# A change to a kernel

A Trainium2 kernel in Tile. Each change is traced through the code before it is run; then its result is given, and at the end why.

## The inputs

From the reference program:

~~~python
D_MODEL = 1024
BATCH = 1
SEQ = 1024
DEPTH = 2
DEC_BATCH = 8
DEC_SEQ = 8
PAST_LEN = 8192
PAGE_SIZE = 128
N_MIXERS = 2
N_CONV_LAYERS = (DEPTH + 1) // 2
N_GDN_LAYERS = DEPTH // 2
D_CONV = D_MODEL
CONV_A_WIDTH = 3
GDN_HEADS = 8
GDN_DK = 128
GDN_DV = 128
GDN_QK = GDN_HEADS * GDN_DK
GDN_VW = GDN_HEADS * GDN_DV
GDN_CONV_CH = 2 * GDN_QK + GDN_VW
GDN_CONV_WIDTH = 4
GDN_IN = GDN_CONV_CH + GDN_VW + 2 * GDN_HEADS
GDN_CHUNK = 64
ALPHA = (2 * DEPTH) ** 0.25
BETA_INIT = (8 * DEPTH) ** -0.25
LN_EPS = 1e-5
NORM_EPS = 1e-6
kernel_name = 'hybrid_shortconv_gdn_adaln_deepnorm_step'
_drawn_inputs = setup_inputs
def setup_inputs(seed: int = 0) -> dict:
    key = jax.random.key(seed)
    ks = jax.random.split(key, 24)
    nrm = lambda k, s, sc: jax.random.normal(k, s, jnp.float32) * sc
    dt = jnp.exp(jax.random.uniform(ks[18], (N_GDN_LAYERS, GDN_HEADS), jnp.float32, np.log(1e-3), np.log(1e-1)))
    return {
        'x_prompt': nrm(ks[0], (BATCH, SEQ, D_MODEL), 1.0),
        'x_sample': nrm(ks[1], (DEC_BATCH, DEC_SEQ, D_MODEL), 1.0),
        'state_conv_a': nrm(ks[2], (N_CONV_LAYERS, DEC_BATCH, CONV_A_WIDTH - 1, D_CONV), 0.5),
        'state_conv_b': nrm(ks[3], (N_GDN_LAYERS, DEC_BATCH, GDN_CONV_WIDTH - 1, GDN_CONV_CH), 1.0),
        'state_ssm_b': nrm(ks[4], (N_GDN_LAYERS, DEC_BATCH, GDN_HEADS, GDN_DK, GDN_DV), 0.1),
        'c_prompt': nrm(ks[5], (BATCH, D_MODEL), 1.0),
        'c_sample': nrm(ks[6], (DEC_BATCH, D_MODEL), 1.0),
        'w_mod': nrm(ks[7], (DEPTH, D_MODEL, 3 * D_MODEL), 0.5 * D_MODEL ** -0.5),
        'b_mod': nrm(ks[8], (DEPTH, 3 * D_MODEL), 0.01),
        'ln_g': 1.0 + nrm(ks[9], (DEPTH, D_MODEL), 0.02),
        'ln_b': nrm(ks[10], (DEPTH, D_MODEL), 0.02),
        'wa_in': nrm(ks[11], (N_CONV_LAYERS, D_MODEL, 4 * D_CONV), D_MODEL ** -0.5),
        'wa_conv': nrm(ks[12], (N_CONV_LAYERS, CONV_A_WIDTH, D_CONV), CONV_A_WIDTH ** -0.5),
        'wa_out': nrm(ks[13], (N_CONV_LAYERS, D_CONV, D_MODEL), BETA_INIT * D_CONV ** -0.5),
        'wb_in': nrm(ks[14], (N_GDN_LAYERS, D_MODEL, GDN_IN), D_MODEL ** -0.5),
        'wb_conv': nrm(ks[15], (N_GDN_LAYERS, GDN_CONV_WIDTH, GDN_CONV_CH), GDN_CONV_WIDTH ** -0.5),
        'wb_a_log': jnp.log(jax.random.uniform(ks[16], (N_GDN_LAYERS, GDN_HEADS), jnp.float32, 1.0, 16.0)),
        'wb_dt_bias': dt + jnp.log(-jnp.expm1(-dt)),
        'wb_norm': 1.0 + nrm(ks[17], (N_GDN_LAYERS, GDN_DV), 0.02),
        'wb_out': nrm(ks[19], (N_GDN_LAYERS, GDN_VW, D_MODEL), BETA_INIT * GDN_VW ** -0.5),
    }
def setup_inputs(seed=0):
    import zlib
    import numpy as np
    out = dict(_drawn_inputs(seed))
    spreads = {}
    factors = {'state_conv_a': 3.93, 'b_mod': 2.715, 'wb_norm': 8.0}
    for name, (base, spread) in spreads.items():
        noise = np.random.default_rng([zlib.crc32(name.encode()), seed]).standard_normal(out[name].shape)
        drawn = base * np.exp(spread * noise) if base else spread * noise
        out[name] = __import__('jax').numpy.asarray(drawn.astype(out[name].dtype))
    for name, factor in factors.items():
        out[name] = (out[name] * factor).astype(out[name].dtype)
    return out
~~~

## The kernel

This version passes the check below. Parts that the changes do not touch are left out, as marked.

~~~python
from contextlib import ExitStack
import concourse.bass as bass
import concourse.tile as tile
from concourse import mybir
from concourse._compat import with_exitstack
F32 = mybir.dt.float32
F32R = mybir.dt.float32r
F16 = mybir.dt.float16
BF16 = mybir.dt.bfloat16
I32 = mybir.dt.int32
AF = mybir.ActivationFunctionType
ALU = mybir.AluOpType
PSUM = bass.MemoryType.PSUM
DRAM = bass.MemoryType.DRAM
P = 128
D = 1024
KT = 8
SEQ = 1024
NB = 8
TS = 8
NS = NB * TS
NT = SEQ + NS
H = 8
ALPHA = 4.0 ** 0.25
LN_EPS = 1e-5
NORM_EPS = 1e-6
GROUPS = ((0, 384), (384, 384), (768, 320))
NEG = -1e30
SC = 1024.0
MARK = None
NPRE = 5
FINE = 2
LAT = 1.2
LATS = 2.0
QKV = 4.0
PHASE = 12.0
DOUBLE = ("qg", "vt", "kt", "att")
LEVELS = (2, 4, 8, 16, 32, 64)
CONSTS = {
    "cons": (("ident", P), ("lev", 64 * len(LEVELS)), ("bsel", NB)),
    "cong": (("tri", P), ("btri", P), ("bones", P), ("ones", P), ("lmask", P), ("lmasks", P), ("m1", P), ("strict", P)),
    "conm": (("sel", 16), ("selp", P), ("sels", NS)),
}
def const_width(group):
    return sum(w for _, w in CONSTS[group])
def const_view(t, name):
    for group in CONSTS.values():
        off = 0
        for n, w in group:
            if n == name:
                return t[:, off:off + w]
            off += w
    raise KeyError(name)
class Clocked:
    def __init__(self, engine):
        self.engine, self.now = engine, 0.0
    def count(self, out, rhs):
        n = 1
        for w in out.shape[1:]:
            n *= w
        self.now += n * (2 if rhs.dtype == F32 else 1) / 2400.0 + 0.002
    def matmul(self, out, lhsT, rhs, **kw):
        self.count(out, rhs)
        self.engine.matmul(out, lhsT=lhsT, rhs=rhs, **kw)
    def transpose(self, out, in_, identity):
        self.count(out, in_)
        self.engine.transpose(out=out, in_=in_, identity=identity)
def bc(ap, axis, shape):
    return ap.unsqueeze(axis).broadcast_to(shape)
@with_exitstack
def tile_trunk(ctx, tc, I, O):
    nc = tc.nc
    V, A, G, T, SY = nc.vector, nc.scalar, nc.gpsimd, Clocked(nc.tensor), nc.sync
    cst = ctx.enter_context(tc.tile_pool(name="cst", bufs=1))
    wpool = ctx.enter_context(tc.tile_pool(name="wpool", bufs=2))
    dram = ctx.enter_context(tc.tile_pool(name="dram", bufs=1, space=DRAM))
    uctx = ctx.enter_context(ExitStack())
    upool = uctx.enter_context(tc.tile_pool(name="upool", bufs=1))
    cons = cst.tile([P, const_width("cons")], F32, name="cons")
# ... lines 80 to 82 left out
    id16 = cst.tile([P, P], F16, name="id16")
    idsc = cst.tile([P, P], F16, name="idsc")
    m1 = cst.tile([P, P], F16, name="m1")
    strict = cst.tile([P, P], F16, name="strict")
    d_y = [dram.tile([KT, P, NT], F32, name=f"d_y{l}") for l in range(2)]
    d_x1 = dram.tile([NT, D], F32, name="d_x1")
    d_gate = dram.tile([2, P, D], F32, name="d_gate")
    d_rows = dram.tile([2, 68, P], F32, name="d_rows")
    d_L = dram.tile([17, P, 4 * P], F32, name="d_L")
    d_o = dram.tile([KT, P, NT], F32, name="d_o")
    sh = [cst.tile([P, KT, 9], F32, name=f"sh{l}") for l in range(2)]
    sc = [cst.tile([P, KT, 9], F32, name=f"sc{l}") for l in range(2)]
    bm = cst.tile([P, 2, 24], F32, name="bm")
    lng = cst.tile([P, KT], F32, name="lng")
    lnb = cst.tile([P, KT], F32, name="lnb")
    wac = cst.tile([P, KT, 3], F32, name="wac")
    wbc = cst.tile([P, 24, 4], F32, name="wbc")
    nrm = cst.tile([P, 1], F32, name="nrm")
    uh = [upool.tile([P, KT, w], F32R, name=f"uh{g}") for g, (_, w) in enumerate(GROUPS)]
    ul = [upool.tile([P, KT, w], F32R, name=f"ul{g}") for g, (_, w) in enumerate(GROUPS)]
    def split(hi, lo, src):
        A.activation(hi, src, AF.Copy)
        V.tensor_tensor(lo, src, hi.bitcast(F32), ALU.subtract)
    def load_w(src, m=P):
        wr = wpool.tile([P, KT, P], F32, name="wr", bufs=1)
        wh = wpool.tile([P, KT, P], F32R, name="wh")
        wl = wpool.tile([P, KT, P], F32R, name="wl")
        SY.dma_start(wr[:, :, :m], src)
        split(wh[:, :, :m], wl[:, :, :m], wr[:, :, :m])
        return wh, wl
    def mm_k(ps, wh, wl, g, k, m=P):
        w = GROUPS[g][1]
        s, e = k == 0, k == KT - 1
        T.matmul(ps[:m, :w], lhsT=wh[:, k, :m], rhs=uh[g][:, k, :], start=s, stop=False)
        T.matmul(ps[:m, :w], lhsT=wh[:, k, :m], rhs=ul[g][:, k, :], start=False, stop=False)
        T.matmul(ps[:m, :w], lhsT=wl[:, k, :m], rhs=uh[g][:, k, :], start=False, stop=e)
    def unit(pool, wh, wl, g, m=P):
        ps = pool.tile([P, 512], F32, name="g")
        for k in range(KT):
            mm_k(ps, wh, wl, g, k, m)
        return ps
    def unit_parts(ps, wh, wl, g):
        for k in range(KT):
            mm_k(ps, wh, wl, g, k)
            if k % FINE == FINE - 1 and k < KT - 1:
                yield
    def rsqrt(pool, x, n, tag, rows=P):
        y = pool.tile([P, n], F32, name=tag + "y")[:rows]
        t = pool.tile([P, n], F32, name=tag + "t")[:rows]
        V.tensor_scalar(t.bitcast(I32), x.bitcast(I32), 1, None, ALU.logical_shift_right)
        V.tensor_scalar(y.bitcast(I32), t.bitcast(I32), -1, 0x5f3759df, ALU.mult, ALU.add)
        for _ in range(3):
            V.tensor_tensor(t, y, x, ALU.mult)
            V.scalar_tensor_tensor(t, t, -0.5, y, ALU.mult, ALU.mult)
            V.scalar_tensor_tensor(y, t, 1.5, y, ALU.add, ALU.mult)
        return y
    def load_wo(l, k, pool):
        wr = wpool.tile([P, KT, P], F32, name="wr", bufs=1).rearrange("p a b -> p (a b)")
        woh = pool.tile([P, D], F32R, name="woh%d" % k)
        wol = pool.tile([P, D], F32R, name="wol%d" % k)
        SY.dma_start(wr, I["wo"][l, k])
        split(woh, wol, wr)
        return woh, wol
    def out_proj(l, wk, po, wo, gP, gS, finish, nb, ln_in=None):
        ys, pss, xts = {}, {}, {}
        def rows(t):
            return (P if t < KT else NS), t * P
        def load_x(t):
            n, o = rows(t)
            xt = xts[t] = wk.tile([P, D], F32, name="xt", bufs=3 if l else 2)
            src = (I["x_p"][o:o + n] if t < KT else I["x_s"]) if l == 0 else d_x1[o:o + n]
            SY.dma_start(xt[:n], src)
            if l == 1:
                G.tensor_tensor(xt[:n], xt[:n], ln_in[0][:n], ALU.mult)
                G.tensor_tensor(xt[:n], xt[:n], ln_in[1][:n], ALU.add)
        def load_y(t, hf):
            n, o = rows(t)
            yr = wk.tile([P, 4, P], F32, name="yr", bufs=3)
            yh = wk.tile([P, 4, P], F32R, name="yh", bufs=nb)
            yl = wk.tile([P, 4, P], F32R, name="yl", bufs=nb)
            SY.dma_start(yr[:, :, :n], d_y[l][4 * hf:4 * hf + 4, :, o:o + n].rearrange("k p t -> p k t"))
            split(yh[:, :, :n], yl[:, :, :n], yr[:, :, :n])
            ys[t, hf] = yh, yl
        def mm(t, hf, nhs=(0, 1)):
            n, o = rows(t)
            if t not in pss:
                pss[t] = po.tile([P, 2, 512], F32, name="po")
            yh, yl = ys[t, hf]
            for q in range(4):
                k = 4 * hf + q
                for lhs, w, a, b in ((yh, 0, True, False), (yh, 1, False, False), (yl, 0, False, True)):
                    for nh in nhs:
                        T.matmul(pss[t][:n, nh], lhsT=lhs[:, q, :n], rhs=wo[k][w][:, 512 * nh:512 * nh + 512],
                                 start=(k == 0 and a), stop=(k == KT - 1 and b))
        def norm(t):
# ... lines 178 to 180 left out
            st = wk.tile([P, 2, 6], F32, name="st", bufs=2)
            mv = wk.tile([P, 2], F32, name="mv", bufs=2)
            ve = wk.tile([P, 1], F32, name="ve", bufs=2)
            nm = wk.tile([P, 1], F32, name="nm", bufs=2)
            for nh in range(2):
                c = slice(512 * nh, 512 * nh + 512)
                tmp = wk.tile([P, 512], F32, name="tmp", bufs=2)
# ... lines 188 to 222 left out
    with ExitStack() as actx:
        ast = actx.enter_context(tc.tile_pool(name="ast", bufs=1))
        gateP = ast.tile([P, D], F32, name="gateP")
        gateS = ast.tile([P, D], F32, name="gateS")
        sA = ExitStack()
        aw = sA.enter_context(tc.tile_pool(name="aw", bufs=2))
        pa = sA.enter_context(tc.tile_pool(name="pa", bufs=6, space=PSUM))
        st_a = aw.tile([P, KT, NB, 2], F32, name="st_a", bufs=1)
        cap = aw.tile([P, KT, 2], F32, name="cap", bufs=1)
        cas = aw.tile([P, KT, NB, 2], F32, name="cas", bufs=1)
        sM = ExitStack()
        mp = sM.enter_context(tc.tile_pool(name="mod", bufs=2, side="right"))
        pm = sM.enter_context(tc.tile_pool(name="pm", bufs=1, space=PSUM))
        cT = mp.tile([P, KT, 9], F32, name="cT", bufs=1)
        csT = mp.tile([P, KT, 32], F32, name="csT", bufs=1)
# ... lines 238 to 241 left out
        conm = mp.tile([P, const_width("conm")], F32, name="conm", bufs=1)
# ... lines 243 to 246 left out
        def mod_part(l, j):
            ps = pm.tile([P, 512], F32, name="mps")
            for half in range(2):
                wm = mp.tile([P, 4, 512], F32, name="wm", bufs=3)
                SY.dma_start(wm, I["wm"][l, j, :, 4 * half:4 * half + 4, :])
                for q in range(4):
                    T.matmul(ps[32 * q:32 * q + 32, :], lhsT=csT[:, 4 * half + q, :], rhs=wm[:, q, :],
                             start=(half == 0), stop=(half == 1), skip_group_check=True)
            part = mp.tile([P, 512], F32, name="part")
            A.activation(part, ps, AF.Copy)
            return part
        def mod_cols(l, j):
            part = mod_part(l, j)
            ps = pm.tile([P, 4, 16], F32, name="mp2")
            for q in range(4):
                T.matmul(ps[:, q, 0:9], lhsT=part[:, q * P:(q + 1) * P], rhs=const_view(conm, "sel")[:, 0:9], start=True, stop=True)
            for q, dst in ((0, sh[l]), (2, sc[l])):
                b0 = (0 if q == 0 else KT) + 2 * j
                V.tensor_tensor(dst[:, 2 * j:2 * j + 2, :], ps[:, q:q + 2, 0:9],
                                bc(bm[:, l, b0:b0 + 2], 2, [P, 2, 9]), ALU.add)
            V.tensor_scalar(sc[l][:, 2 * j:2 * j + 2, :], sc[l][:, 2 * j:2 * j + 2, :], 1.0, None, ALU.add)
        def mod_gate(l, j, gp, gs):
            part = mod_part(l, 4 + j)
            bg = mp.tile([P, 512], F32, name="bg", bufs=1)
            SY.dma_start(bg, I["b_mod"][l, 2 * D + 512 * j:2 * D + 512 * (j + 1)].partition_broadcast(P))
            c = slice(512 * j, 512 * j + 512)
            ps = pm.tile([P, 512], F32, name="mp2")
            T.matmul(ps, lhsT=const_view(conm, "selp"), rhs=part, start=True, stop=True)
            V.tensor_tensor(gp[:, c], ps, bg, ALU.add)
            ps = pm.tile([P, 512], F32, name="mp2")
            T.matmul(ps[:NS], lhsT=const_view(conm, "sels"), rhs=part, start=True, stop=True)
            V.tensor_tensor(gs[:NS, c], ps[:NS], bg[:NS], ALU.add)
        W0 = []
        first = [[pa.tile([P, 512], F32, name="g") for _ in range(3)] for _ in range(2)]
        for j in range(4):
# ... lines 282 to 284 left out
            for k in (2 * j, 2 * j + 1):
                xr = mp.tile([P, NT], F32, name="xr")
                uf = mp.tile([P, NT], F32, name="uf")
# ... lines 288 to 301 left out
        def chan_a(j, pre=None):
            get = {}
            def gemm(kind, i, g):
                if pre is not None and i < 2:
                    return pre[i][g]
                if i not in get:
                    get[i] = load_w(I["wa"][4 * j + i])
                return unit(pa, get[i][0], get[i][1], g)
            sz = aw.tile([P, NT], F32, name="sz")
            cs = aw.tile([P, NT], F32, name="cs")
            xb = aw.tile([P, 1106], F32, name="xb")
            acc = aw.tile([P, 1104], F32, name="acc", bufs=1)
# ... lines 314 to 350 left out
        g1P = mp.tile([P, NT], F32, name="xr")[:, :D]
        g1S = mp.tile([P, NT], F32, name="uf")[:, :D]
# ... lines 353 to 357 left out
        wop = actx.enter_context(tc.tile_pool(name="wop", bufs=1, side="right"))
# ... lines 359 to 368 left out
        wk = sO.enter_context(tc.tile_pool(name="wkA", bufs=1))
        po = sO.enter_context(tc.tile_pool(name="poA", bufs=3, space=PSUM))
        ptr = sO.enter_context(tc.tile_pool(name="ptr", bufs=2, space=PSUM))
        gp = wk.tile([P, KT, 9], F32, name="gp", bufs=1)
        bp = wk.tile([P, KT, 9], F32, name="bp", bufs=1)
# ... lines 374 to 376 left out
        def finish_a(t, n, o, xh):
            SY.dma_start(d_x1[o:o + n], xh[:n])
            g, off = (t // 3, (t % 3) * P) if t < KT else (2, 2 * P)
            for hf in range(2):
                tp = ptr.tile([P, 512], F32, name="g")
                uf = wk.tile([P, 4, P], F32, name="uf", bufs=2)
# ... lines 383 to 398 left out
    with ExitStack() as bctx:
        gc = bctx.enter_context(tc.tile_pool(name="gc", bufs=1))
        pgb = bctx.enter_context(tc.tile_pool(name="pgb", bufs=2, space=PSUM))
        pt = bctx.enter_context(tc.tile_pool(name="pt", bufs=2, space=PSUM))
        psc = bctx.enter_context(tc.tile_pool(name="psc", bufs=1, space=PSUM))
        st_b = gc.tile([P, 24, NB, 3], F32, name="st_b")
        cbp = gc.tile([P, 24, 3], F32, name="cbp")
        cbs = gc.tile([P, 24, NB, 3], F32, name="cbs")
        SY.dma_start(st_b, I["st_b"])
        beta = gc.tile([P, 68], F32, name="beta")
        neg = gc.tile([P, 68], F32, name="neg")
        ktf = gc.tile([P, 68], F32, name="ktf")
        Gc = gc.tile([P, 2, 68], F32, name="Gc")
        egl = gc.tile([P, 68], F32, name="egl")
        bsc = gc.tile([P, 68], F32, name="bsc")
        bis = gc.tile([P, 68], F32, name="bis")
        sB = ExitStack()
        bw = sB.enter_context(tc.tile_pool(name="bw", bufs=1))
        sB2 = ExitStack()
        bw2 = sB2.enter_context(tc.tile_pool(name="bw2", bufs=1))
        gt = tc.tile_pool(name="gt", bufs=1)
        gtp = gt.__enter__()
        def gates():
            cong = gtp.tile([P, const_width("cong")], F32, name="cong")
# ... lines 423 to 425 left out
            def tmp(name, w=68):
                return gtp.tile([P, w], F32, name=name)
            ba = bw.tile([P, 1152], F32, name="xb", bufs=2)[:16]
            adt = gtp.tile([P, 2, 8], F32, name="adt")
# ... lines 430 to 436 left out
            ps = pt.tile([P, 9, 16], F32, name="t0")
            for c in range(9):
                T.transpose(out=ps[:, c, :], in_=ba[:, c * P:(c + 1) * P], identity=ident[:16, :16])
            X = gtp.tile([P, 2, 68], F32, name="X")
            AD = gtp.tile([P, 2, 68], F32, name="AD")
# ... lines 442 to 466 left out
            ps = pt.tile([P, 2, 68], F32, name="t1")
# ... lines 468 to 475 left out
            pr = pt.tile([P, 2, P], F32, name="t0")
            T.transpose(out=pr[:68, 0], in_=Gc[:, 0], identity=ident)
            T.transpose(out=pr[:68, 1], in_=eg, identity=ident)
            rows = gtp.tile([68, 2, P], F32, name="rows")
# ... lines 480 to 489 left out
            for q in range(17):
                rb = gtp.tile([P, 4, P], F32, name="rb", bufs=2)
                SY.dma_start(rb, d_rows[0, 4 * q:4 * q + 4, :].partition_broadcast(P))
                for u in range(4):
                    V.scalar_tensor_tensor(rb[:, u], rb[:, u], Gc[:, 0, 4 * q + u:4 * q + u + 1],
                                           const_view(cong, "lmask" if q < 16 else "lmasks"), ALU.subtract, ALU.min)
                A.activation(rb, rb, AF.Exp)
                SY.dma_start(d_L[q], rb.rearrange("p u t -> p (u t)"))
                yield 2
        def silu_s(dst, acc):
            av = acc[:, 1024:1112].rearrange("p (b t) -> p b t", t=11)
            A.activation(dst.rearrange("p (b t) -> p b t", t=TS), av[:, :, 3:11], AF.Silu)
        heads = {}
        def qkv(h, w):
            p, hp = h // 2, h % 2
            hs = slice(64 * hp, 64 * hp + 64)
            if w == 0:
                if hp == 0:
                    heads[-1 - p] = (bw2.tile([P, 1, 2, P], F32, name="kqs", bufs=2), bw2.tile([P, P], F32, name="vss", bufs=2))
                heads[h] = ([bw.tile([P, 4, 2, P], F32, name="kq%d" % hf, bufs=2) for hf in range(2)], [])
            kq, vT = heads[h]
            kqs, vss = heads[-1 - p]
            if w == 2:
                vT += [bw2.tile([P, 512], F32, name="vT%d" % hf) for hf in range(2)]
            ci = 8 * w + h
            wh, wl = load_w(I["wb"][3 * h + w])
            xb = bw.tile([P, 1152], F32, name="xb", bufs=2)[:, :1115]
            acc = bw.tile([P, 1112], F32, name="acc")
# ... lines 518 to 520 left out
            for g, (o, n) in enumerate(GROUPS):
                ps = pgb.tile([P, 512], F32, name="g")
# ... lines 523 to 536 left out
            for hf in range(2):
                a = acc[:, 512 * hf:512 * hf + 512]
                if w == 2:
                    A.activation(vT[hf], a, AF.Silu)
                else:
                    A.activation(kq[hf][:, :, 1 - w], a.rearrange("p (c t) -> p c t", t=P), AF.Silu)
            silu_s(vss[:, hs] if w == 2 else kqs[:, 0, 1 - w, hs], acc)
            if w == 2:
                done(("gemm", h), QKV)
            if h == H - 1 and w == 2:
                SY.dma_start(O["cb_p"], cbp)
                SY.dma_start(O["cb_s"], cbs)
        def gate_z(h):
            wh, wl = load_w(I["wb"][24 + h])
            sz = bw.tile([P, 1152], F32, name="xb", bufs=2)
            ot = bw.tile([P, 1112], F32, name="acc")[:, :NT]
            SY.dma_start(ot, d_o[h])
            for g, (o, n) in enumerate(GROUPS):
                ps = pgb.tile([P, 512], F32, name="g")
                yield from unit_parts(ps, wh, wl, g)
                A.activation(sz[:, o:o + n], ps[:, :n], AF.Silu)
                yield
            G.tensor_tensor(ot, ot, sz[:, :NT], ALU.mult)
            SY.dma_start(d_y[1][h], ot)
        def transp(src_list, tg, dst=None):
            ps = pt.tile([P, 4, P], F32, name=tg)
            for c, s in enumerate(src_list):
                T.transpose(out=ps[:, c], in_=s, identity=ident)
            return ps
        def sumsq(ps, nu, tag, x):
            sq = bw.tile([P, 4], F32, name=tag)
            for c in range(nu):
                junk = bw.tile([P, P], BF16, name="junk%d" % x)
                A.activation(junk, ps[:, c], AF.Square, accum_out=sq[:, c:c + 1])
            return sq
        def part(t, s, i):
            return t.rearrange("p c (n two s) -> p (c n) two s", two=2, s=s)[:, :, i]
        def prep(r, nu, kq, vT, col, Lsrc, eGsrc, levels, x, pool):
            tg = "t%d" % (x % 2)
            three = ((0, 0), (1, 0), (0, 1))
            def new(name, shape=(P, nu, P), dt=F32):
                own = name in ("Lt", "tmp", "AH", "DH", "EH", "Y", "YH", "W")
                nb = 2 if name in DOUBLE and x == 1 else 1
                return (bw2 if own and pool is bw else pool).tile(list(shape), dt, name="%s%d" % (name, x), bufs=nb)
# ... lines 581 to 589 left out
            r["qg"] = qg
            ps = transp([kq[:, c, 0] for c in range(nu)], tg)
            sk = sumsq(ps, nu, "sk%d" % x, x)
            V.tensor_scalar(sk[:, :nu], sk[:, :nu], NORM_EPS, None, ALU.add)
            rk = rsqrt(bw, sk[:, :nu], nu, "rk%d" % x)
            kn = new("tmp")
            V.tensor_tensor(kn, ps[:, :nu], bc(rk, 2, [P, nu, P]), ALU.mult)
            yield 0.2
            G.tensor_tensor(qg, kq[:, :, 1], qg, ALU.mult)
            ps = transp(vT, tg)
            vt = new("vt")
            A.activation(vt, ps[:, :nu], AF.Copy)
            r["vt"] = vt
            if nu > 1:
                done(("vt",) + r["id"])
            kt = new("kt")
            G.tensor_tensor(kt, kn, bc(ktf[:, col:col + nu], 2, [P, nu, P]), ALU.mult)
            r["kt"] = kt
            yield 4.0
            ps = transp([kn[:, c] for c in range(nu)], tg)
            A.activation(kq[:, :, 0], ps[:, :nu], AF.Copy)
            yield 0.9
            AT = new("tmp")
            att = new("att")
            r["att"] = att
            for c0 in range(0, nu, 2):
                m = min(2, nu - c0)
                ps = pt.tile([P, 2, 2, P], F32, name=tg)
                for c in range(c0, c0 + m):
                    T.matmul(ps[:, c - c0].rearrange("p a t -> p (a t)"), lhsT=kq[:, c, 0],
                             rhs=kq[:, c].rearrange("p a t -> p (a t)"), start=True, stop=True)
                    V.scalar_tensor_tensor(AT[:, c], ps[:, c - c0, 0], bsc[:, col + c:col + c + 1], Lt[:, c], ALU.mult, ALU.mult)
                V.tensor_tensor(att[:, c0:c0 + m], ps[:, :m, 1], Lt[:, c0:c0 + m], ALU.mult)
            AH = new("AH", (P, 2, nu, P), F16)
            DH = new("DH", (P, 2, nu, P), F16)
            EH = new("EH", (P, 2, nu, P), F16)
            f = "p a c t -> p (a c) t"
            A.activation(AH[:, 0], AT, AF.Copy)
            G.tensor_copy(DH[:, 0], bc(idsc, 1, [P, nu, P]))
            G.memset(DH[:, 1], 0.0)
            V.tensor_tensor(AH[:, 1], AT, AH[:, 0], ALU.subtract)
            V.tensor_tensor(EH.rearrange(f), AH.rearrange(f), bc(m1, 1, [P, 2 * nu, P]), ALU.mult)
            V.tensor_tensor(EH[:, 0], EH[:, 0], bc(idsc, 1, [P, nu, P]), ALU.add)
            G.tensor_tensor(AH.rearrange(f), AH.rearrange(f), bc(strict, 1, [P, 2 * nu, P]), ALU.mult)
            ps = transp([kq[:, c, 1] for c in range(nu)], tg)
            r["sq"] = sumsq(ps, nu, "sq%d" % x, x)
            yield 3.5
            def flip(src, dst, s, i):
                pe = pt.tile([P, 2, 4, 64], F32, name=tg)
                rhs = part(id16.unsqueeze(1), s, i)
                for a in range(2):
                    for c in range(nu):
                        T.matmul(pe[:, a, c].rearrange("p (n s) -> p n s", s=s), lhsT=src[:, a, c], rhs=rhs, start=True, stop=True)
                for a in range(2):
                    A.activation(part(dst[:, a], s, i), pe[:, a, :nu].rearrange("p c (n s) -> p (c n) s", s=s), AF.Copy)
            flip(EH, DH, 1, 0)
            yield 1.0
            for s in levels:
                lv = lev[:, 64 * LEVELS.index(s):64 * LEVELS.index(s) + 64]
                ps = pt.tile([P, 4, 64], F32, name=tg)
# ... lines 650 to 654 left out
                Y = new("Y", (P, nu, 64))
                YH = new("YH", (P, 2, nu, 64), F16)
                V.tensor_tensor(Y, ps[:, :nu], bc(lv, 1, [P, nu, 64]), ALU.mult)
                if s > 2:
                    flip(DH, EH, s // 2, 1)
                A.activation(YH[:, 0], Y, AF.Copy)
                V.tensor_tensor(YH[:, 1], Y, YH[:, 0], ALU.subtract)
                yield 1.4
                ps = pt.tile([P, 4, 64], F32, name=tg)
                if s < 64:
                    for c in range(nu):
                        for a, b in three:
                            T.matmul(ps[:, c], lhsT=EH[:, a, c], rhs=YH[:, b, c], start=a + b == 0, stop=b == 1)
                    w = ps[:, :nu].rearrange("p c (n s) -> p (c n) s", s=s)
                    A.activation(part(DH[:, 0], s, 0), w, AF.Copy, scale=1.0 / SC)
                    V.scalar_tensor_tensor(part(DH[:, 1], s, 0), w, 1.0 / SC, part(DH[:, 0], s, 0), ALU.mult, ALU.subtract)
                    yield 1.0
            if nu > 1 and r["id"][0]:
                yield from until(("scan", r["id"][0] - 1, x))
            E = new("E")
            if s < 64:
                flip(DH, EH, s, 1)
            G.tensor_tensor(E, EH[:, 0], EH[:, 1], ALU.add)
            if s == 64:
                for c in range(nu):
                    for a, b in three:
                        T.matmul(ps[:64, c], lhsT=YH[:, b, c], rhs=EH[:, a, c, 64:], start=a + b == 0, stop=b == 1)
                A.activation(E[:64, :, 64:], ps[:64, :nu], AF.Copy, scale=1.0 / SC)
            r["E"] = E
            yield 1.0
        def norm_out(r, ops, store):
            nu, x = r["nu"], r["x"]
            so = sumsq(ops, nu, "so%d" % x, x)
            V.tensor_scalar(so[:, :nu], so[:, :nu], 1.0 / P, NORM_EPS * NORM_EPS * P, ALU.mult, ALU.add)
            V.scalar_tensor_tensor(so[:, :nu], r["sq"][:, :nu], NORM_EPS * P, so[:, :nu], ALU.mult, ALU.add)
            f = rsqrt(bw, so[:, :nu], nu, "f%d" % x)
            os_ = r["qg"]
            V.tensor_tensor(os_, ops[:, :nu], bc(f, 2, [P, nu, P]), ALU.mult)
            if nu > 1:
                done(("read",) + r["id"])
            yield 3.5
            ps = transp([os_[:, c] for c in range(nu)], r["tg"])
            oT = r["kt"] if nu > 1 else r["qg"]
            A.activation(oT, ps[:, :nu], AF.Copy, scale=nrm)
            store(oT)
        def scan(h, hf, r):
            ops = psc.tile([P, 4, P], F32, name="o")
            col = r["col"]
            S = heads.get(("S", h))
            for c in range(4):
                ps = psc.tile([P, 4, P], F32, name="s")
                if S is None:
                    R = r["vt"][:, c]
                else:
                    T.matmul(ps[:, 0], lhsT=r["kq"][:, c, 0], rhs=S, start=True, stop=True)
                    R = bw.tile([P, P], F32, name="R", bufs=2)
                    V.scalar_tensor_tensor(R, ps[:, 0], neg[:, col + c:col + c + 1], r["vt"][:, c], ALU.mult, ALU.add)
                    yield 0.55
                T.matmul(ps[:, 1], lhsT=r["E"][:, c], rhs=R, start=True, stop=True)
                vn = bw.tile([P, P], F32, name="vn", bufs=2)
                V.tensor_scalar(vn, ps[:, 1], bis[:, col + c:col + c + 1], None, ALU.mult)
                yield 0.55
                T.matmul(ps[:, 2], lhsT=r["kt"][:, c], rhs=vn, start=True, stop=True)
                Sn = bw.tile([P, P], F32, name="S", bufs=2)
                if S is None:
                    V.tensor_copy(Sn, ps[:, 2])
                else:
                    V.scalar_tensor_tensor(Sn, S, egl[:, col + c:col + c + 1], ps[:, 2], ALU.mult, ALU.add)
                    T.matmul(ops[:, c], lhsT=r["qg"][:, c], rhs=S, start=True, stop=False)
                T.matmul(ops[:, c], lhsT=r["att"][:, c], rhs=vn, start=S is None, stop=True)
                S = Sn
                yield 0.55
            heads["S", h] = S
            if hf == 1:
                SY.dma_start(O["s_p"][h], S)
            done(("scan", h, hf))
            yield 0.0
            yield from norm_out(r, ops, lambda oT: SY.dma_start(d_o[h, :, 512 * hf:512 * hf + 512], oT.rearrange("p u t -> p (u t)")))
            done(("norm", h, hf))
        def sample(p):
            kqs, vss = heads[-1 - p]
            r = {}
            def load_s0(hp):
                s0 = pools[0].tile([P, NB, P], F32, name="S0")
                SY.dma_start(s0, I["s0"][:, 2 * p + hp].rearrange("b k v -> k b v"))
                return s0
            yield from prep(r, 1, kqs, [vss], 64 + p, d_L[16, :, p * P:(p + 1) * P], d_rows[1, 64 + p:65 + p, :], (2, 4), 2, pools[0])
            col, tg = r["col"], r["tg"]
            x = pools[0].tile([P, 4, P], F32, name="vx")[:, :2].rearrange("p a (h t) -> p a h t", h=2)
            G.tensor_copy(x[:, 0].rearrange("p h t -> p (h t)"), kqs[:, 0, 0])
            G.tensor_copy(x[:, 1].rearrange("p h t -> p (h t)"), r["qg"][:, 0])
            ks = pools[0].tile([P, 4, P], F32, name="vx")[:, :2].rearrange("p a (h t) -> p a h t", h=2)
            for hp in range(2):
                s0 = load_s0(hp)
                yield 3
                kS = pt.tile([P, 2, NS], F32, name=tg)
                for b in range(NB):
                    ts = slice(b * TS, b * TS + TS)
                    T.matmul(kS[:, :, ts], lhsT=s0[:, b], rhs=x[:, :, hp, ts], start=True, stop=True)
                A.activation(ks[:, :, hp], kS, AF.Copy)
            yield 1
            ks = ks.rearrange("p a h t -> p a (h t)")
            tp = pt.tile([P, P], F32, name=tg)
            T.transpose(out=tp, in_=ks[:, 0], identity=ident)
            R = pools[0].tile([P, P], F32, name="Rs")
            V.scalar_tensor_tensor(R, tp, neg[:, col:col + 1], r["vt"][:, 0], ALU.mult, ALU.add)
            yield 1
            tp = pt.tile([P, P], F32, name=tg)
            T.matmul(tp, lhsT=r["E"][:, 0], rhs=R, start=True, stop=True)
            vn = pools[0].tile([P, P], F32, name="Rs")
            V.tensor_scalar(vn, tp, bis[:, col:col + 1], None, ALU.mult)
            yield 1
            tp = pt.tile([P, P], F32, name=tg)
            T.matmul(tp, lhsT=ks[:, 1], rhs=ident, start=True, stop=False)
            T.matmul(tp, lhsT=r["att"][:, 0], rhs=vn, start=False, stop=True)
            ops = r["new"]("os")
            A.activation(ops[:, 0], tp, AF.Copy)
            def store(oT):
                for hp in range(2):
                    SY.dma_start(d_o[2 * p + hp, :, SEQ:NT], oT[:, 0, 64 * hp:64 * hp + 64])
            yield from norm_out(r, ops, store)
            done(("sample", p))
            for hp in range(2):
                s0 = load_s0(hp)
                yield 4
                G.tensor_tensor(s0, s0, bc(r["gl"][:, NB * hp:NB * hp + NB], 2, [P, NB, P]), ALU.mult)
                rr = slice(64 * hp, 64 * hp + 64)
                for bb in range(2):
                    vx = pools[0].tile([P, 4, P], F32, name="vx")
                    V.tensor_tensor(vx[rr], bc(vn[rr], 1, [64, 4, P]), bc(bsel[rr, 4 * bb:4 * bb + 4], 2, [64, 4, P]), ALU.mult)
                    ps = pt.tile([P, 4, P], F32, name=tg)
                    T.matmul(ps.rearrange("p b v -> p (b v)"), lhsT=r["kt"][rr, 0],
                             rhs=vx[rr].rearrange("p b v -> p (b v)"), start=True, stop=True)
                    V.tensor_tensor(s0[:, 4 * bb:4 * bb + 4], s0[:, 4 * bb:4 * bb + 4], ps, ALU.add)
                    yield 3
                SY.dma_start(O["s_s"][:, 2 * p + hp].rearrange("b k v -> k b v"), s0)
            done(("sampled", p))
        chains, waiting, fillers = [], [], [[], []]
        finished = set()
        def start(gen, lat=0.0, scale=1.0):
            chains.append([T.now + lat, len(finished), gen, scale])
        def when(keys, make, lat=0.0, scale=1.0):
            waiting.append((set(keys), make, lat, scale))
        def done(key, lat=0.0):
            finished.add(key)
            for w in list(waiting):
                if w[0] <= finished:
                    waiting.remove(w)
                    start(w[1](), w[2] + lat, w[3])
        def until(*keys):
            while not set(keys) <= finished:
                yield 0.3
        def prep_half(h, hf):
            kq, vT = heads[h]
            r = heads[h, hf] = {"id": (h, hf)}
            u0 = 8 * h + 4 * hf
            yield from prep(r, 4, kq[hf], [vT[hf][:, c * P:(c + 1) * P] for c in range(4)], u0,
                            d_L[2 * h + hf], d_rows[1, u0:u0 + 4, :], LEVELS, hf, bw)
            done(("prep", h, hf))
        def early_wo():
            sB2.close()
            wop = octx.enter_context(tc.tile_pool(name="wopB", bufs=1, side="right"))
            for k in range(NPRE):
                wo.append(load_wo(1, k, wop))
                yield 2.0
        def all_gates():
            yield from gates()
            gt.__exit__(None, None, None)
            pools.append(sB2.enter_context(tc.tile_pool(name="sp", bufs=1)))
            done("gates")
# ... lines 825 to 828 left out
        for h in range(H):
            for w in range(3):
# ... lines 831 to 837 left out
                fillers[0].append((set(need), qkv, (h, w)))
            fillers[1].append(({("norm", h, 0), ("norm", h, 1), ("sample", h // 2)}, gate_z, (h,)))
            for hf in range(2):
                need = [("gemm", h)]
                if h:
                    need.append(("prep", h - 1, hf))
                if h > hf:
                    need.append(("norm", h - 1 - hf, hf))
                when(need, lambda h=h, hf=hf: prep_half(h, hf), PHASE * hf, LAT)
                need = [("prep", h, hf)]
                if hf or h:
                    last = (h, 0) if hf else (h - 1, 1)
                    need += [("scan",) + last, ("read",) + last]
                when(need, lambda h=h, hf=hf: scan(h, hf, heads[h, hf]), 0.0, LAT)
            if h % 2:
                need = [("gemm", h), "gates", ("prep", h, 0)]
                if h > 1:
                    need.append(("sampled", h // 2 - 1))
                when(need, lambda h=h: sample(h // 2), 0.0, LATS)
        when([("prep", H - 1, 0), ("prep", H - 1, 1), ("sampled", H // 2 - 1)], early_wo)
        filler = None
        while chains or filler or fillers[0] or fillers[1]:
            chains.sort(key=lambda v: (v[0], v[1]))
            if not filler:
                for q in fillers:
                    if q and q[0][0] <= finished:
                        _, make, args = q.pop(0)
                        filler = make(*args)
                        break
            if chains and (chains[0][0] <= T.now or not filler):
                cur = chains[0]
                T.now = max(T.now, cur[0])
                if MARK:
                    MARK(cur[2], nc)
                try:
                    lat = next(cur[2])
                    cur[0] = T.now + lat * cur[3]
                except StopIteration:
                    chains.remove(cur)
            else:
                assert filler, (finished, waiting, fillers)
                if MARK:
                    MARK(filler, nc)
# ... lines 881 to 886 left out
    with ExitStack() as fctx:
        wk = fctx.enter_context(tc.tile_pool(name="wkB", bufs=1))
        po = fctx.enter_context(tc.tile_pool(name="poB", bufs=4, space=PSUM))
        for k in range(NPRE, KT):
            wo.append(load_wo(1, k, wk))
        gP = wk.tile([P, D], F32, name="gP")
        gS = wk.tile([P, D], F32, name="gS")
# ... lines 894 to 896 left out
        for n in ("ln_g", "ln_b"):
            for l in range(2):
                t = wk.tile([P, D], F32, name="%s%d" % (n, l))
                SY.dma_start(t, I[n][l].partition_broadcast(P))
                lnv.append(t)
        def finish_b(t, n, o, xh):
            G.tensor_tensor(xh[:n], xh[:n], lnv[1][:n], ALU.mult)
            V.tensor_tensor(xh[:n], xh[:n], lnv[3][:n], ALU.add)
            SY.dma_start(O["y_p"][o:o + n] if t < KT else O["y_s"], xh[:n])
        out_proj(1, wk, po, wo, gP, gS, finish_b, 6, (lnv[0], lnv[2]))
_OUT = (("y_p", (SEQ, D)), ("y_s", (NS, D)), ("ca_p", (P, KT, 2)), ("cb_p", (P, 24, 3)), ("s_p", (H, P, P)),
# ... lines 908 to 936 left out
def kernel(**inputs):
# ... lines 938 to 941 left out
    def cols(w, order=None):
        n = w.shape[-1] // P
        t = w.reshape(KT, P, n, P)
        if order is not None:
            t = t[:, :, order]
        return np.ascontiguousarray(t.transpose(2, 1, 0, 3))
# ... lines 948 to 981 left out
    I = {k: nc.dram_tensor(f"in_{k}_dram", v.shape, mybir.dt.from_np(v.dtype), kind="ExternalInput").ap() for k, v in arr.items()}
    O = {k: nc.dram_tensor(f"out_{i}_dram", s, F32, kind="ExternalOutput").ap() for i, (k, s) in enumerate(_OUT)}
# ... lines 984 to 998 left out
~~~

## The check

Each version is built for the chip and then run in the instruction-level simulator with its race detector on. The run must end, and the outputs must be finite and agree with the reference within bounds. A version can fail by a data race, a semaphore race, a deadlock, NaN or inf, wrong values, a read of memory that it has not written, or a refusal by the build. The simulator fills memory that was never written with NaN and refuses most reads of bytes that still belong to an earlier tile. Tile gives a tile its slot at its first write; tiles of one tag take their slots in the order in which the code first writes them, while other ready work may be reordered; a deadlock over slots is found when the kernel is built. The race detector takes semaphore waits and drains, with what follows from them, as order. Queue order serves between TensorE's matmuls and transposes, except in the row-tile case below; on another engine it does not order a compute instruction's write after an earlier compute instruction's read, whatever the distance. It also counts as data races, when nothing orders them, two engines on one PSUM bank and 32-partition quadrant, reads included; two matmuls from different row tiles of one tiling mode into one bank and quadrant; and two Pool instructions in which different Q7 cores both read or both write the same 16 partitions, the cores being counted from each operand's start partition. A wait on an engine's compute instruction covers its earlier compute instructions. Most reads of SBUF or PSUM bytes last written under another tensor's name are refused, padding included.

## Change 1, to the kernel above

~~~diff
--- before.py
+++ after.py
@@ -30,8 +30,7 @@
 MARK = None
 NPRE = 5
 FINE = 2
-LAT = 1.2
-LATS = 2.0
+SLACK = 0.0
 QKV = 4.0
 PHASE = 12.0
 DOUBLE = ("qg", "vt", "kt", "att")
@@ -51,26 +50,40 @@
                 return t[:, off:off + w]
             off += w
     raise KeyError(name)
-class Clocked:
-    def __init__(self, engine):
-        self.engine, self.now = engine, 0.0
-    def count(self, out, rhs):
-        n = 1
-        for w in out.shape[1:]:
-            n *= w
-        self.now += n * (2 if rhs.dtype == F32 else 1) / 2400.0 + 0.002
-    def matmul(self, out, lhsT, rhs, **kw):
-        self.count(out, rhs)
-        self.engine.matmul(out, lhsT=lhsT, rhs=rhs, **kw)
-    def transpose(self, out, in_, identity):
-        self.count(out, in_)
-        self.engine.transpose(out=out, in_=in_, identity=identity)
+class Clock:
+    ready = {}
+    PRICE = {"T": (0.002, 0.0, 0.0, 0.12), "V": (0.06, 1.05e-3, 0.07, 0.13), "A": (0.1, 0.72e-3, 0.0, 0.18),
+             "G": (0.1, 1.9e-3, 0.0, 0.16), "D": (0.0, 0.0, 0.0, 2.2)}
+    def __init__(self, engine, kind):
+        self.engine, self.kind, self.now = engine, kind, 0.0
+    def __getattr__(self, name):
+        call = getattr(self.engine, name)
+        def run(*args, **kw):
+            aps = [x for x in (kw.get("out"), *args, kw.get("accum_out")) if hasattr(x, "free_size")]
+            aps += [x for k, x in kw.items() if k not in ("out", "accum_out") and hasattr(x, "free_size")]
+            fixed, each, psum, seen = self.PRICE[self.kind]
+            n = aps[0].free_size()
+            t = fixed + each * n + (psum if any(x.space == PSUM for x in aps[1:]) else 0.0)
+            if self.kind == "T":
+                t += n * (2 if aps[-1].dtype == F32 else 1) / 2400.0
+            start = max([self.now if self.kind != "D" else 0.0] + [self.ready.get(x.name, 0.0) for x in aps])
+            if self.kind == "D":
+                start = max(start, self.queue.now)
+                t = n * 5e-4
+            else:
+                self.now = start + t
+            for x in [aps[0]] + [x for x in (kw.get("accum_out"),) if x is not None]:
+                self.ready[x.name] = start + t + seen
+            return call(*args, **kw)
+        return run
 def bc(ap, axis, shape):
     return ap.unsqueeze(axis).broadcast_to(shape)
 @with_exitstack
 def tile_trunk(ctx, tc, I, O):
     nc = tc.nc
-    V, A, G, T, SY = nc.vector, nc.scalar, nc.gpsimd, Clocked(nc.tensor), nc.sync
+    V, A, G, T, SY = (Clock(e, k) for e, k in ((nc.vector, "V"), (nc.scalar, "A"), (nc.gpsimd, "G"), (nc.tensor, "T"), (nc.sync, "D")))
+    SY.queue = T
+    Clock.ready.clear()
     cst = ctx.enter_context(tc.tile_pool(name="cst", bufs=1))
     wpool = ctx.enter_context(tc.tile_pool(name="wpool", bufs=2))
     dram = ctx.enter_context(tc.tile_pool(name="dram", bufs=1, space=DRAM))
@@ -495,7 +508,7 @@
                                            const_view(cong, "lmask" if q < 16 else "lmasks"), ALU.subtract, ALU.min)
                 A.activation(rb, rb, AF.Exp)
                 SY.dma_start(d_L[q], rb.rearrange("p u t -> p (u t)"))
-                yield 2
+                yield rb
         def silu_s(dst, acc):
             av = acc[:, 1024:1112].rearrange("p (b t) -> p b t", t=11)
             A.activation(dst.rearrange("p (b t) -> p b t", t=TS), av[:, :, 3:11], AF.Silu)
@@ -542,7 +555,7 @@
                     A.activation(kq[hf][:, :, 1 - w], a.rearrange("p (c t) -> p c t", t=P), AF.Silu)
             silu_s(vss[:, hs] if w == 2 else kqs[:, 0, 1 - w, hs], acc)
             if w == 2:
-                done(("gemm", h), QKV)
+                done(("gemm", h), Clock.ready[kq[1].name] - T.now)
             if h == H - 1 and w == 2:
                 SY.dma_start(O["cb_p"], cbp)
                 SY.dma_start(O["cb_s"], cbs)
@@ -564,7 +577,7 @@
                 T.transpose(out=ps[:, c], in_=s, identity=ident)
             return ps
         def sumsq(ps, nu, tag, x):
-            sq = bw.tile([P, 4], F32, name=tag)
+            sq = bw.tile([P, 4], F32, name=tag, bufs=2)
             for c in range(nu):
                 junk = bw.tile([P, P], BF16, name="junk%d" % x)
                 A.activation(junk, ps[:, c], AF.Square, accum_out=sq[:, c:c + 1])
@@ -594,7 +607,7 @@
             rk = rsqrt(bw, sk[:, :nu], nu, "rk%d" % x)
             kn = new("tmp")
             V.tensor_tensor(kn, ps[:, :nu], bc(rk, 2, [P, nu, P]), ALU.mult)
-            yield 0.2
+            yield 0.0
             G.tensor_tensor(qg, kq[:, :, 1], qg, ALU.mult)
             ps = transp(vT, tg)
             vt = new("vt")
@@ -605,10 +618,10 @@
             kt = new("kt")
             G.tensor_tensor(kt, kn, bc(ktf[:, col:col + nu], 2, [P, nu, P]), ALU.mult)
             r["kt"] = kt
-            yield 4.0
+            yield kn
             ps = transp([kn[:, c] for c in range(nu)], tg)
             A.activation(kq[:, :, 0], ps[:, :nu], AF.Copy)
-            yield 0.9
+            yield kq
             AT = new("tmp")
             att = new("att")
             r["att"] = att
@@ -633,7 +646,7 @@
             G.tensor_tensor(AH.rearrange(f), AH.rearrange(f), bc(strict, 1, [P, 2 * nu, P]), ALU.mult)
             ps = transp([kq[:, c, 1] for c in range(nu)], tg)
             r["sq"] = sumsq(ps, nu, "sq%d" % x, x)
-            yield 3.5
+            yield EH
             def flip(src, dst, s, i):
                 pe = pt.tile([P, 2, 4, 64], F32, name=tg)
                 rhs = part(id16.unsqueeze(1), s, i)
@@ -643,7 +656,7 @@
                 for a in range(2):
                     A.activation(part(dst[:, a], s, i), pe[:, a, :nu].rearrange("p c (n s) -> p (c n) s", s=s), AF.Copy)
             flip(EH, DH, 1, 0)
-            yield 1.0
+            yield DH, AH
             for s in levels:
                 lv = lev[:, 64 * LEVELS.index(s):64 * LEVELS.index(s) + 64]
                 ps = pt.tile([P, 4, 64], F32, name=tg)
@@ -659,7 +672,7 @@
                     flip(DH, EH, s // 2, 1)
                 A.activation(YH[:, 0], Y, AF.Copy)
                 V.tensor_tensor(YH[:, 1], Y, YH[:, 0], ALU.subtract)
-                yield 1.4
+                yield YH, EH
                 ps = pt.tile([P, 4, 64], F32, name=tg)
                 if s < 64:
                     for c in range(nu):
@@ -668,7 +681,7 @@
                     w = ps[:, :nu].rearrange("p c (n s) -> p (c n) s", s=s)
                     A.activation(part(DH[:, 0], s, 0), w, AF.Copy, scale=1.0 / SC)
                     V.scalar_tensor_tensor(part(DH[:, 1], s, 0), w, 1.0 / SC, part(DH[:, 0], s, 0), ALU.mult, ALU.subtract)
-                    yield 1.0
+                    yield DH
             if nu > 1 and r["id"][0]:
                 yield from until(("scan", r["id"][0] - 1, x))
             E = new("E")
@@ -681,7 +694,7 @@
                         T.matmul(ps[:64, c], lhsT=YH[:, b, c], rhs=EH[:, a, c, 64:], start=a + b == 0, stop=b == 1)
                 A.activation(E[:64, :, 64:], ps[:64, :nu], AF.Copy, scale=1.0 / SC)
             r["E"] = E
-            yield 1.0
+            yield E
         def norm_out(r, ops, store):
             nu, x = r["nu"], r["x"]
             so = sumsq(ops, nu, "so%d" % x, x)
@@ -692,7 +705,7 @@
             V.tensor_tensor(os_, ops[:, :nu], bc(f, 2, [P, nu, P]), ALU.mult)
             if nu > 1:
                 done(("read",) + r["id"])
-            yield 3.5
+            yield os_
             ps = transp([os_[:, c] for c in range(nu)], r["tg"])
             oT = r["kt"] if nu > 1 else r["qg"]
             A.activation(oT, ps[:, :nu], AF.Copy, scale=nrm)
@@ -709,11 +722,11 @@
                     T.matmul(ps[:, 0], lhsT=r["kq"][:, c, 0], rhs=S, start=True, stop=True)
                     R = bw.tile([P, P], F32, name="R", bufs=2)
                     V.scalar_tensor_tensor(R, ps[:, 0], neg[:, col + c:col + c + 1], r["vt"][:, c], ALU.mult, ALU.add)
-                    yield 0.55
+                    yield R
                 T.matmul(ps[:, 1], lhsT=r["E"][:, c], rhs=R, start=True, stop=True)
                 vn = bw.tile([P, P], F32, name="vn", bufs=2)
                 V.tensor_scalar(vn, ps[:, 1], bis[:, col + c:col + c + 1], None, ALU.mult)
-                yield 0.55
+                yield vn
                 T.matmul(ps[:, 2], lhsT=r["kt"][:, c], rhs=vn, start=True, stop=True)
                 Sn = bw.tile([P, P], F32, name="S", bufs=2)
                 if S is None:
@@ -723,7 +736,7 @@
                     T.matmul(ops[:, c], lhsT=r["qg"][:, c], rhs=S, start=True, stop=False)
                 T.matmul(ops[:, c], lhsT=r["att"][:, c], rhs=vn, start=S is None, stop=True)
                 S = Sn
-                yield 0.55
+                yield Sn
             heads["S", h] = S
             if hf == 1:
                 SY.dma_start(O["s_p"][h], S)
@@ -746,24 +759,24 @@
             ks = pools[0].tile([P, 4, P], F32, name="vx")[:, :2].rearrange("p a (h t) -> p a h t", h=2)
             for hp in range(2):
                 s0 = load_s0(hp)
-                yield 3
+                yield s0, x
                 kS = pt.tile([P, 2, NS], F32, name=tg)
                 for b in range(NB):
                     ts = slice(b * TS, b * TS + TS)
                     T.matmul(kS[:, :, ts], lhsT=s0[:, b], rhs=x[:, :, hp, ts], start=True, stop=True)
                 A.activation(ks[:, :, hp], kS, AF.Copy)
-            yield 1
+            yield ks
             ks = ks.rearrange("p a h t -> p a (h t)")
             tp = pt.tile([P, P], F32, name=tg)
             T.transpose(out=tp, in_=ks[:, 0], identity=ident)
             R = pools[0].tile([P, P], F32, name="Rs")
             V.scalar_tensor_tensor(R, tp, neg[:, col:col + 1], r["vt"][:, 0], ALU.mult, ALU.add)
-            yield 1
+            yield R
             tp = pt.tile([P, P], F32, name=tg)
             T.matmul(tp, lhsT=r["E"][:, 0], rhs=R, start=True, stop=True)
             vn = pools[0].tile([P, P], F32, name="Rs")
             V.tensor_scalar(vn, tp, bis[:, col:col + 1], None, ALU.mult)
-            yield 1
+            yield vn
             tp = pt.tile([P, P], F32, name=tg)
             T.matmul(tp, lhsT=ks[:, 1], rhs=ident, start=True, stop=False)
             T.matmul(tp, lhsT=r["att"][:, 0], rhs=vn, start=False, stop=True)
@@ -776,7 +789,7 @@
             done(("sample", p))
             for hp in range(2):
                 s0 = load_s0(hp)
-                yield 4
+                yield s0
                 G.tensor_tensor(s0, s0, bc(r["gl"][:, NB * hp:NB * hp + NB], 2, [P, NB, P]), ALU.mult)
                 rr = slice(64 * hp, 64 * hp + 64)
                 for bb in range(2):
@@ -786,21 +799,25 @@
                     T.matmul(ps.rearrange("p b v -> p (b v)"), lhsT=r["kt"][rr, 0],
                              rhs=vx[rr].rearrange("p b v -> p (b v)"), start=True, stop=True)
                     V.tensor_tensor(s0[:, 4 * bb:4 * bb + 4], s0[:, 4 * bb:4 * bb + 4], ps, ALU.add)
-                    yield 3
+                    yield s0
                 SY.dma_start(O["s_s"][:, 2 * p + hp].rearrange("b k v -> k b v"), s0)
             done(("sampled", p))
         chains, waiting, fillers = [], [], [[], []]
         finished = set()
-        def start(gen, lat=0.0, scale=1.0):
-            chains.append([T.now + lat, len(finished), gen, scale])
-        def when(keys, make, lat=0.0, scale=1.0):
-            waiting.append((set(keys), make, lat, scale))
+        def at(what):
+            if isinstance(what, tuple):
+                return max(at(x) for x in what)
+            return T.now + what if isinstance(what, float) else Clock.ready[what.name]
+        def start(gen, lat=0.0):
+            chains.append([T.now + lat, len(finished), gen])
+        def when(keys, make, lat=0.0):
+            waiting.append((set(keys), make, lat))
         def done(key, lat=0.0):
             finished.add(key)
             for w in list(waiting):
                 if w[0] <= finished:
                     waiting.remove(w)
-                    start(w[1](), w[2] + lat, w[3])
+                    start(w[1](), w[2] + lat)
         def until(*keys):
             while not set(keys) <= finished:
                 yield 0.3
@@ -843,17 +860,17 @@
                     need.append(("prep", h - 1, hf))
                 if h > hf:
                     need.append(("norm", h - 1 - hf, hf))
-                when(need, lambda h=h, hf=hf: prep_half(h, hf), PHASE * hf, LAT)
+                when(need, lambda h=h, hf=hf: prep_half(h, hf), PHASE * hf)
                 need = [("prep", h, hf)]
                 if hf or h:
                     last = (h, 0) if hf else (h - 1, 1)
                     need += [("scan",) + last, ("read",) + last]
-                when(need, lambda h=h, hf=hf: scan(h, hf, heads[h, hf]), 0.0, LAT)
+                when(need, lambda h=h, hf=hf: scan(h, hf, heads[h, hf]))
             if h % 2:
                 need = [("gemm", h), "gates", ("prep", h, 0)]
                 if h > 1:
                     need.append(("sampled", h // 2 - 1))
-                when(need, lambda h=h: sample(h // 2), 0.0, LATS)
+                when(need, lambda h=h: sample(h // 2))
         when([("prep", H - 1, 0), ("prep", H - 1, 1), ("sampled", H // 2 - 1)], early_wo)
         filler = None
         while chains or filler or fillers[0] or fillers[1]:
@@ -870,8 +887,7 @@
                 if MARK:
                     MARK(cur[2], nc)
                 try:
-                    lat = next(cur[2])
-                    cur[0] = T.now + lat * cur[3]
+                    cur[0] = at(next(cur[2])) + SLACK
                 except StopIteration:
                     chains.remove(cur)
             else:
~~~

### Trace

1. The hunks, in order.
 - Constants: `LAT`, `LATS` go, `SLACK = 0.0` comes.
 - `Clocked` (TensorE only) becomes `Clock`, wrapped round all five engines; it keeps a `ready` time per tensor name.
 - `V, A, G, T, SY` are rebuilt, `SY.queue = T`, `Clock.ready.clear()`.
 - `gates`: `yield 2` becomes `yield rb`.
 - `qkv`: `done(("gemm", h), QKV)` takes a computed latency.
 - `sumsq`: tag `sk/sq/so` gets `bufs=2` in `bw`.
 - `prep`, `norm_out`, `scan`, `sample`: number yields become tile yields.
 - `at`, `start`, `when`, `done` and the main loop drop the scale and use `at(...)`.
 No instruction, operand, shape or PSUM tag changes; only the order in which generators are interleaved, and one buffer count.

2. Does the wrapper pass calls through unchanged? `return call(*args, **kw)` forwards everything. For `T.matmul(ps, lhsT=..., rhs=..., start=..., stop=...)` the list is `[ps, lhsT, rhs]`, booleans having no `free_size`; `aps[-1]` is the rhs. For `T.transpose(out=..., in_=..., identity=...)` it is `[out, in_, identity]`. For `A.activation(junk, ps[:, c], AF.Square, accum_out=sq[...])` the first entry is `junk`, and `accum_out` also gets a ready time. `self.queue` is read only for kind "D" and is set before the first DMA. `T.now = max(...)` sets an ordinary attribute. No hardware instruction is added.

3. Is every yielded thing accepted by `at`? Floats: `until` yields 0.3, `early_wo` 2.0, `scan` 0.0, the changed `prep` line 0.0. Tuples recurse: `DH, AH`, `YH, EH`, `s0, x`. Tiles need an earlier write through a wrapper:
 - `rb`: `A.activation(rb, rb, AF.Exp)`.
 - `kn`: `V.tensor_tensor(kn, ...)`. `kq`: `A.activation(kq[:, :, 0], ...)`.
 - `EH`, `DH`, `YH`, `E`, `os_`, `R`, `vn`, `Sn`: each written a few lines above.
 - `s0`: the DMA in `load_s0`. `x`: two `G.tensor_copy`. `ks`: `A.activation(ks[:, :, hp], kS, ...)`.
 In `sample`, `x` is the tile view, while in `prep` `x` is the int, which is never yielded. The bare `yield`s in `gate_z` belong to fillers, which printed code does not pass through `at`. Parts of `gates` and `prep` are left out, so integer yields there cannot be excluded from the page.

4. With a different interleaving, can a tag's slot be wanted in code before its last reader is written? Per-half tags first. For x=0, `prep_half(h, 0)` needs `("norm", h-1, 0)`: qg, vt, kt, att with one buffer have all their readers in code by then. For x=1 it needs `("norm", h-2, 1)`; so prep (3,1) may precede norm (2,1), and two generations live. `DOUBLE` gives those four tags 2 buffers.

5. `sq` also outlives `prep`: `r["sq"][:, :nu]` is read in `norm_out`. Under one buffer, prep (3,1) writing `sq1` before norm (2,1) would wait for a reader that lies behind it. `bufs=2` covers it: prep (4,1) needs norm (2,1), so a third generation cannot start. `sk` is used up before the next yield, as is `so`. The `rsqrt` outputs `rk`, `f` are also read before a yield. The growth is nine tags of [P, 4] F32, padded to 32 bytes each: 288 bytes per partition.

6. `E` has one buffer for x=1. Its first write comes after `yield from until(("scan", h-1, x))`, so its old readers are traced first. For s=64, `ps = pt.tile(...)` sits before that wait, but its first write is after it, and the slot is taken only then. `tmp`, `AH`, `DH`, `EH`, `Y`, `YH` die inside one prep, and `("prep", h-1, hf)` orders the preps. That question closes.

7. PSUM: is a `pt` tile held over a yield? `ps` of the transposes, `flip`'s `pe`, the level products, and `tp` in `sample` are consumed before the next yield. One delayed case: `vx` has one buffer and serves both `x` and `ks`, so the hp=0 write to `ks` must wait until hp=1's matmuls have read `x`. The first `kS` then keeps one of the two `t0` slots. The hp=1 matmuls need only s0 and the other `t0` slot. prep and norm of half 0 may come between with `t0` tiles; each is drained by an instruction that does not need `ks` or a second `t0` tile, so the other slot keeps turning over. The ordering within tags `vx` and `t0` is satisfiable whichever interleaving occurs.

8. `psc` tags `o` and `s` have one buffer and are held over yields. `scan` needs `("scan",) + last` and `("read",) + last`; `read` is marked after the `V.tensor_tensor(os_, ops...)`. Thus one scan is open at a time. The `ops[:, c]` pair (start, stop) has no yield within it. `S`, `R`, `vn` at two buffers follow one serial chain.

9. A data order that rests on time: `prep_half(0, 0)` needs only `("gemm", 0)` in print, yet reads `d_L[0]`, which `gates` writes. Does the new clock let prep overtake gates? Estimated pace of a gates trip: DMA about 2.46, four V ops about 0.8 with 0.13 visibility, ACT 0.47 + 0.18, near 4 per q. A qkv filler costs 3·8·1088/2400 ≈ 10.9, three per head ≈ 33. prep (h, 0) comes near 33(h+1) and needs q = 2h, about 8h after the loop starts. At h=1 that is q=2 long before 66; at h=7, q=14 near 56 against 264. Engine lead is bounded since each `load_w` splits on A and V and T stalls on `wh`, `wl`. The start of `all_gates` and the `need` lists are left out, but the margin is wide. `sample` needs the key "gates" itself.

10. Can the loop spin? `until` advances `T.now` by 0.3 when no filler is left, so any chain with a later ready time is reached. `early_wo` closes `sB2` only after prep 7 of both halves and `("sampled", 3)`; remaining norm and `gate_z` use `bw`. `gt` is left before `sp` opens. These are key-driven.

11. DRAM and SBUF dependencies are still recorded by Tile from the traced order, so new interleavings get their own waits, and same-bank accesses of two engines stay serialized. The Trainium skill's PSUM page says a `first_mm` clears bits over the bank and quadrants; the groups in `pgb` open across yields own their banks, so interleaved matmuls elsewhere leave them alone.

12. Weighing: no fault followed to the end. The riskiest access is `norm_out`'s read of `r["sq"]` for half 1 after the next prep has written its own; `sq = bw.tile([P, 4], F32, name=tag, bufs=2)` closes it. Residual risk lies in left-out yields and in slot deadlock from an interleaving not worked out here. The forecast is a pass.

Verdict before the run: it passes the check (chance of passing: 80 in 100).

### Result

The version passed the check.

## Why change 1 passed

A near version deadlocked:

~~~text
DeadlockException: Deadlock detected!
Tile qg1_7827 (needed by I-7828, InstDMACopy from kernel.py::77) is waiting for a slot of tag 'qg1' (without tag= or offset=, a tile's tag is its name) of pool 'bw' (bufs=2); all of that tag's slots are held by qg1_5149, qg1_6360.
Tile qg2_9836 (needed by I-9837, InstDMACopy from kernel.py::77) is waiting for a slot of tag 'qg2' (without tag= or offset=, a tile's tag is its name) of pool 'sp' (bufs=1); all of that tag's slots are held by qg2_7167.
[cut]
~~~

From that version to this one:

~~~diff
--- before.py
+++ after.py
@@ -578,5 +578,5 @@
             return ps
         def sumsq(ps, nu, tag, x):
-            sq = bw.tile([P, 4], F32, name=tag)
+            sq = bw.tile([P, 4], F32, name=tag, bufs=2)
             for c in range(nu):
                 junk = bw.tile([P, P], BF16, name="junk%d" % x)
~~~

The place most likely to break was the `sq` tag in `bw`. `prep` writes it through `r["sq"] = sumsq(ps, nu, "sq%d" % x, x)`, and its last reader is far away, in `norm_out`: `V.scalar_tensor_tensor(so[:, :nu], r["sq"][:, :nu], ...)`. For half 1 the only norm that a new prep waits for is `("norm", h - 1 - hf, hf)`, so prep (h,1) may be traced before norm (h-1,1). Two `sq1` tiles then live at once. `bufs=2` holds both, and the norm of h-2 being required keeps a third out.

The near version had one slot there. A later `sq1` write would then wait for a reader that stands behind it: the norm's own `sumsq` must first write the one-buffer tag `junk1`, and its turn there comes after the `junk1` tile that the waiting activation itself writes. Its message names `qg1`, with both slots held by `qg1_5149` and `qg1_6360`, and `qg2` with its one slot held. Those waits are likely downstream: `qg` is also read and reused in `norm_out` (`os_ = r["qg"]`), so stalled norms keep its slots. The printed part of the message does not name `sq`; the one-line difference points to it. That line doubles the `sk` and `so` tags as well, but those tiles are used up before the next yield. That one tag's tiles are first written, and so take their slots, in code order comes from the check's statement; the message shows only which tiles hold the slots.

The passing kernel before the change had one buffer; there the hand-set latencies likely kept the norm ahead of the next `sq1`.

On a chip. No chip run of this version is shown, and a pass in the simulator leaves that open.

The trace in hindsight. Step 5 decided it: it named `sq` as a tile living from `prep` to `norm_out`, and gave the two-generation bound. Its "nine tags" holds: sk, sq, so for x = 0, 1, 2, at 32 bytes each, 288 bytes. Step 7 says "`vx` has one buffer" and so `ks` "must wait until hp=1's matmuls have read `x`". `pools.append(sB2.enter_context(tc.tile_pool(name="sp", bufs=1)))` makes that true only if `pools[0]` is `sp`; the near message's pool `sp` (bufs=1) with `qg2` supports it, so the step stands. Steps 3 and 9 rest partly on left-out lines, and step 9's times are estimates. The pass settles the doubts about unprinted yields and slot deadlock.

To carry over. When a change lets generators interleave in a new order, list every tile that lives from one generator into another and check that its tag has as many buffers as the start conditions, and any wait before its first write as for `E`, allow generations.
